# A change to a kernel

A Trainium2 kernel in Tile. Each change is traced through the code before it is run; then its result is given, and at the end why.

## The inputs

From the reference program:

~~~python
D_MODEL = 2048
BATCH = 1
SEQ = 256
DEPTH = 1
DEC_BATCH = 8
DEC_SEQ = 4
PAST_LEN = 2048
PAGE_SIZE = 128
MIX_WIDTH = D_MODEL
GLA_WIDTH = MIX_WIDTH // 2
HGRN_WIDTH = MIX_WIDTH - GLA_WIDTH
GLA_HEADS = 4
GLA_DK = GLA_WIDTH // 2 // GLA_HEADS
GLA_DV = GLA_WIDTH // GLA_HEADS
GLA_RANK = 16
GLA_TAU = 16.0
HGRN_EXPAND = 128
HGRN_HEADS = HGRN_WIDTH // HGRN_EXPAND
HGRN_DI = HGRN_WIDTH // HGRN_HEADS
D_FF = ((8 * D_MODEL // 3 + 255) // 256) * 256
CHUNK = 64
EPS = 1e-6
IN_SIZES = (GLA_HEADS * GLA_DK,
            GLA_HEADS * GLA_DK,
            GLA_WIDTH,
            GLA_RANK,
            GLA_WIDTH,
            HGRN_HEADS * HGRN_EXPAND,
            HGRN_HEADS * HGRN_EXPAND,
            HGRN_WIDTH,
            HGRN_WIDTH)
IN_WIDTH = sum(IN_SIZES)
kernel_name = "hymba_gla_hgrn2_macaron_step"
_drawn_inputs = setup_inputs
def setup_inputs(seed: int = 0) -> dict:
    key = jax.random.key(seed)
    ks = jax.random.split(key, 16)
    f32 = jnp.float32
    def nrm(k, shape, scale):
        return jax.random.normal(k, shape, f32) * scale
    return {
        "x_prompt": nrm(ks[0], (BATCH, SEQ, D_MODEL), 1.0),
        "x_sample": nrm(ks[1], (DEC_BATCH, DEC_SEQ, D_MODEL), 1.0),
        "state_gla": nrm(ks[2], (DEPTH, DEC_BATCH, GLA_HEADS, GLA_DK, GLA_DV), 1.0),
        "state_hgrn": nrm(ks[3], (DEPTH, DEC_BATCH, HGRN_HEADS, HGRN_EXPAND, HGRN_DI), 1.0),
        "norm_gains": 1.0 + nrm(ks[4], (DEPTH, 6, D_MODEL), 0.02),
        "ffn1_w_in": nrm(ks[5], (DEPTH, D_MODEL, 2 * D_FF), D_MODEL ** -0.5),
        "ffn1_w_out": nrm(ks[6], (DEPTH, D_FF, D_MODEL), D_FF ** -0.5),
        "ffn2_w_in": nrm(ks[7], (DEPTH, D_MODEL, 2 * D_FF), D_MODEL ** -0.5),
        "ffn2_w_out": nrm(ks[8], (DEPTH, D_FF, D_MODEL), D_FF ** -0.5),
        "mix_w_in": nrm(ks[9], (DEPTH, D_MODEL, IN_WIDTH), D_MODEL ** -0.5),
        "gla_w_gate_up": nrm(ks[10], (DEPTH, GLA_RANK, GLA_HEADS * GLA_DK), GLA_RANK ** -0.5),
        "gla_b_gate": nrm(ks[11], (DEPTH, GLA_HEADS * GLA_DK), 0.01),
        "gla_norm": 1.0 + nrm(ks[12], (DEPTH, GLA_DV), 0.02),
        "hgrn_gamma": nrm(ks[13], (DEPTH, HGRN_HEADS * HGRN_EXPAND), 0.1),
        "hgrn_norm": 1.0 + nrm(ks[14], (DEPTH, HGRN_DI), 0.02),
        "mix_w_out": nrm(ks[15], (DEPTH, MIX_WIDTH, D_MODEL), MIX_WIDTH ** -0.5),
    }
def setup_inputs(seed=0):
    import zlib
    import numpy as np
    out = dict(_drawn_inputs(seed))
    spreads = {}
    factors = {'gla_b_gate': 8.0, 'gla_norm': 5.893, 'hgrn_norm': 5.808}
    for name, (base, spread) in spreads.items():
        noise = np.random.default_rng([zlib.crc32(name.encode()), seed]).standard_normal(out[name].shape)
        drawn = base * np.exp(spread * noise) if base else spread * noise
        out[name] = __import__('jax').numpy.asarray(drawn.astype(out[name].dtype))
    for name, factor in factors.items():
        out[name] = (out[name] * factor).astype(out[name].dtype)
    return out
~~~

## The kernel

This version passes the check below. Parts that the changes do not touch are left out, as marked.

~~~python
import math
from contextlib import ExitStack
import concourse.bass as bass
import concourse.tile as tile
from concourse import mybir
from concourse.masks import make_identity
from concourse._compat import with_exitstack
F32 = mybir.dt.float32
F32R = mybir.dt.float32r
U8 = mybir.dt.uint8
AF = mybir.ActivationFunctionType
ALU = mybir.AluOpType
PSUM = bass.MemoryType.PSUM
P = 128
TP = 256
TS = 32
T = TP + TS
NB = 8
ST = 4
D = 2048
KT = D // P
DFF = 5632
CH = 512
NCH = DFF // CH
EPS = 1e-6
LEVELS = 8
QSCALE = 128.0 ** -0.5
RAW_BUFS = 3
# ... lines 29 to 35 stand in the diff
        self.tc, self.nc, self.rawp, self.hlp = tc, tc.nc, rawp, hlp
        self.srcs, self.raws, self.parts = [], {}, {}
        self.loaded = self.split = self.used = 0
        self.extra, self.extra_units = None, ()
        self.behind = None
    def begin_extra(self, pool, units):
        self.extra, self.extra_units = pool, units
    def add(self, src):
        self.srcs.append(src)
    def load_parts(self, queues):
        raw = self.rawp.tile([P, 1024], F32, name=f"raw{self.loaded}", tag="raw")
        self.raws[self.loaded] = raw
        self.loaded += 1
        for k, queue in enumerate(queues):
            queue.dma_start(raw[:, k * 512:(k + 1) * 512], self.srcs[0][:, k, :])
            yield
    def load(self):
        i, src = self.loaded, self.srcs[self.loaded]
        raw = self.rawp.tile([P, 1024], F32, name=f"raw{i}", tag="raw")
        if isinstance(src, list):
            for c, part in src:
                w = part.shape[2]
                self.nc.sync.dma_start(raw.rearrange("p (a b) -> p a b", b=512)[:, :, c:c + w], part)
        else:
            self.nc.sync.dma_start(raw.rearrange("p (a b) -> p a b", b=src.shape[2]), src)
        self.raws[i] = raw
        self.loaded += 1
    def fill(self):
        while self.loaded < min(len(self.srcs), self.split + RAW_BUFS):
            self.load()
    def part(self):
        for _ in self.pieces(1):
            pass
    def pieces(self, n):
        i = self.split
        raw = self.raws.pop(i)
        pool = self.extra if i in self.extra_units else self.hlp
        h = pool.tile([P, 1024], F32R, name=f"wh{i}", tag="wh")
        l = pool.tile([P, 1024], F32R, name=f"wl{i}", tag="wl")
        self.parts[i] = (h, l)
        self.split += 1
        for c in range(0, 1024, 1024 // n):
            c = slice(c, c + 1024 // n)
            if i + c.start == 0 and n > 1:
                i1 = self.nc.vector.tensor_copy(h[:, c], raw[:, c]).ins
            else:
                i1 = self.nc.scalar.activation(h[:, c], raw[:, c], AF.Copy).ins
            i2 = self.nc.vector.tensor_tensor(l[:, c], raw[:, c], h[:, c].bitcast(F32), op=ALU.subtract).ins
            yield i1, i2
    def room(self):
        more = self.split in self.extra_units
        held = sum((i in self.extra_units) == more for i in range(self.used, self.split))
        return held < (2 if more else HL_BUFS)
    def ahead(self, most=99):
        if self.behind is not None:
            behind, self.behind = self.behind, None
            with ExitStack() as es:
                for ins in behind:
                    es.enter_context(self.tc.issue_after(ins))
                self.ahead(most)
            return
        self.fill()
        while self.split < len(self.srcs) and self.room() and most:
            self.part()
            self.fill()
            most -= 1
    def next(self):
        if self.used >= self.split:
            self.ahead()
        p = self.parts.pop(self.used)
        self.used += 1
        return p
def trunk_kernel(tc, *args):
    with tc.tile_pool(name="guard", bufs=1) as pool:
        span = pool.tile([P, 2, 12], F32, name="span")
        over = pool.tile([1, 1], mybir.dt.int32, name="over")
        again = trunk(tc, *args, (span, over))
        with tc.If(again > 0, preferred_fallthrough_block=True, label="again"):
            trunk(tc, *args, None)
@with_exitstack
def trunk(ctx, tc, x_prompt, x_sample, state_gla, state_hgrn, norm_gains, f1_in, f1_out, f2_in, f2_out,
# ... lines 117 to 119 left out
    V, S, G, PE = nc.vector, nc.scalar, nc.gpsimd, nc.tensor
    blockwise = guard is not None
    span, over = guard or (None, None)
    const = ctx.enter_context(tc.tile_pool(name="const", bufs=1))
# ... lines 124 to 144 left out
        ins = S.activation(out, in_, func, **kw).ins
# ... lines 146 to 149 left out
        return mmp.tile([P, 512], F32, name=name, tag="mm")
    def auxtile(name):
        return aux.tile([P, 512], F32, name=name, tag="aux")
    W = Weights(tc, rawp, hlp)
    def block_units(w, col, k0, nk, width=512):
        per = 1024 // width
        for k in range(k0, k0 + nk, per):
            W.add(w[k * P:(k + per) * P, col:col + width].rearrange("(k p) c -> p k c", p=P))
    def pair_units(w, col0, col1, nk):
        for k in range(0, nk, 2):
            W.add([(256 * i, w[k * P:(k + 2) * P, c:c + 256].rearrange("(k p) c -> p k c", p=P))
                   for i, c in enumerate((col0, col1))])
    def ffn_ops():
        ops = [("in", 0, 1)]
        for c in range(1, NCH - 1):
            ops += [("in", c, 1), ("out", c - 1, 1)]
        return ops + [("in", NCH - 1, 1), ("out", NCH - 2, 2)]
    def ffn_units(w_in, w_out):
        for kind, c, n in ffn_ops():
            if kind == "in":
                block_units(w_in, c * CH, 0, KT)
                block_units(w_in, DFF + c * CH, 0, KT)
            else:
                for o in range(4):
                    block_units(w_out, o * 512, 4 * c, 4 * n)
    HORDER = [("hfq", 0), ("hi", 0), ("hfq", 1), ("hi", 1), ("hfq", 2), ("hfq", 3)]
    def wider(n):
        return {i for i in range(n - 44, n + 4) if i // 2 % 3 == (n + 2) // 2 % 3}
    ffn_units(f1_in[0], f1_out[0])
    mixer_start = len(W.srcs)
    mi = mix_in[0]
    for g in range(2):
        pair_units(mi, 256 * g, 512 + 256 * g, KT)
        block_units(mi, 1024 + 512 * g, 0, KT)
    for kind, g in HORDER:
        if kind == "hi":
            block_units(mi, 5136 + 512 * g, 0, KT)
        else:
            pair_units(mi, 4112 + 256 * g, 3088 + 256 * g, KT)
    for col in (2064, 2576, 6160, 6672):
        block_units(mi, col, 0, KT)
    for o in range(4):
        block_units(mix_out[0], o * 512, 0, KT)
    ffn2_start = len(W.srcs)
    ffn_units(f2_in[0], f2_out[0])
    ident = const.tile([P, P], F32, name="ident")
    make_identity(nc, ident)
    onesD = const.tile([P, P], F32, name="onesD")
    G.memset(onesD, 1.0 / D)
    epst = const.tile([P, 1], F32, name="epst")
    G.memset(epst, EPS)
    gate = const.tile([P, 3], F32, name="gate")
    prm = const.tile([P, 111], F32, name="prm")
    hg1 = const.tile([P, 2 * KT], F32, name="hg1")
    lb = const.tile([P, 8], F32, name="lb")
    omlb = const.tile([P, 8], F32, name="omlb")
    AHEAD = 4
    UPDATED = 8
    EARLY = 4
    x = [xpool.tile([P, T], F32, name=f"x{k}") for k in range(KT)]
    y = [xpool.tile([P, T], F32, name=f"y{k}") for k in range(KT)]
    xh = [xpool.tile([P, T], F32R, name=f"xh{k}") for k in range(KT)]
    xl = [xpool.tile([P, T], F32R, name=f"xl{k}") for k in range(KT)]
    rt = xpool.tile([P, T], F32, name="rt")
    rp = xpool.tile([P, T], F32, name="rp")
    acc = xpool.tile([P, T], F32, name="acc")
    def gain(i, k):
        return prm[:, i * KT + k:i * KT + k + 1]
    def split_to(parts, src, col):
        i1 = S.activation(parts[0], src, AF.Copy, scale=col).ins
        i2 = V.scalar_tensor_tensor(parts[1], src, col, parts[0].bitcast(F32), op0=ALU.mult, op1=ALU.subtract).ins
        return i1, i2
    def split_x(gi, k):
        return split_to((xh[k], xl[k]), x[k], gain(gi, k))
    first = ExitStack()
    ldp = first.enter_context(tc.tile_pool(name="ld", bufs=4, side="right"))
    stage = ldp.tile([96, P], F32, name="stage", bufs=1)
    stage2 = ldp.tile([P, P], F32, name="stage2", bufs=1)
    xins = [ldp.tile([P, 3, 512], F32, name=f"xin{s}", tag="xin") for s in range(4)]
    def load_prompt(c0, c1):
# ... lines 230 to 251 stand in the diff
    G.dma_start(stage2[12:14, :], gla_norm.rearrange("o (k p) -> (o k) p", p=P))
    G.dma_start(stage2[14:15, :], hgrn_norm)
    warm = auxtile("warm")
    for _ in range(WARM):
        last = PE.transpose(warm[:, 0:P], ident, ident).ins
# ... lines 257 to 263 stand in the diff
        for t in range(2):
            PE.transpose(tp[:, t * P:(t + 1) * P], xins[s][:, t, c], ident)
        first.last = PE.transpose(tp[:, TP:TP + P], xins[s][:, 2, c], ident).ins
        if k == 0:
            i1, i2 = split_to((xh[k], xl[k]), tp[:, 0:T], gain(0, k))
            return S.activation(x[k], tp[:, 0:T], AF.Copy).ins, i2
        if k < 4:
            V.tensor_copy(x[k], tp[:, 0:T])
            return split_to((xh[k], xl[k]), tp[:, 0:T], gain(0, k))
        if k % 2:
            S.activation(x[k], tp[:, 0:T], AF.Copy)
# ... lines 275 to 281 stand in the diff
                es.enter_context(tc.issue_after(i))
            chain["pin"] = f(*args)
    pieces = W.pieces(2)
    after((), lambda: next(pieces))
    after((), x_tile, 0)
    with tc.issue_after(first.last):
        for _ in range(WARM // 4):
            PE.transpose(warm[:, 0:P], ident, ident)
    made = []
# ... lines 291 to 297 stand in the diff
            pieces = W.pieces(2)
            after((), lambda: next(pieces))
            after(made[-1:], x_tile, 3)
            after((), lambda: next(pieces))
            after(made[-1:], x_tile, 4)
            W.behind = chain["pin"]
        elif k + 3 < KT:
            after(made[-1:], x_tile, k + 3)
        return chain["pin"]
    def prm2():
# ... lines 308 to 315 stand in the diff
        V.tensor_tensor(lb, gam, lb, op=ALU.subtract)
        act(lb, lb, AF.Exp)
        V.reciprocal(omlb, lb)
        V.tensor_tensor(omlb, lb, omlb, op=ALU.mult)
        V.tensor_tensor(lb, omlb, omlb, op=ALU.subtract)
        V.tensor_scalar(omlb, lb, -1.0, 1.0, op0=ALU.mult, op1=ALU.add)
    def sq_add(src, k, pool=0, late=KT, n=KT):
        sq = acc if k == 0 else sqp.tile([P, T], F32, name="sq", tag="sq")
        if k < late:
            ins = S.activation(sq, src, AF.Square).ins
        else:
            ins = V.tensor_tensor(sq, src, src, op=ALU.mult).ins
        if 0 < k < n:
            (G if k < pool else V).tensor_tensor(acc, acc, sq, op=ALU.add)
        return sq, ins
    def mean_cols(ms, parts, c0, c1, start):
        for i, part in enumerate(parts):
            for t, toks in enumerate(part):
                ins = PE.matmul(ms[:, c0 + t:c0 + t + 1], toks, onesD[:, 0:1], start=start and i + t == 0,
                                stop=i == len(parts) - 1, skip_group_check=True).ins
        rc = colp.tile([P, c1 - c0], F32, name="rc", tag="rc")
        act(rc, ms[:, c0:c1], AF.Sqrt, bias=epst)
        V.reciprocal(rc, rc)
        return rc, ins
    def spread(rc, name):
        ps = auxtile(name)
        for t in range(3):
            eye = ident if t < 2 else ident[:, P - TS:P]
            PE.matmul(ps[:, t * P:min(t * P + P, T)], rc[:, t:t + 1].broadcast_to([P, P]), eye, start=t == 0,
                      stop=True, skip_group_check=True)
        return ps
    def rstd(dst, parts, name):
        ms = auxtile(name)
        for i, part in enumerate(parts):
            PE.matmul(ms[:, 0:T], onesD, part, start=i == 0, stop=i == len(parts) - 1)
        act(dst, ms[:, 0:T], AF.Sqrt, bias=epst)
        return V.reciprocal(dst, dst).ins
    class PreNorm:
        def __init__(self, name, update, ahead, made=None):
            self.name, self.update, self.ahead, self.late, self.made = name, update, ahead, [], made
        def tick0(self, k):
            if k + self.ahead < KT:
                self.split = self.update(k + self.ahead)
        def tick1(self, k):
            if k < 8:
                with tc.issue_after(self.split[0]), tc.issue_after(self.split[1]):
                    for j in (2 * k, 2 * k + 1):
                        sq_add(x[j], j)
            if k == 9:
                ins = rstd(rt, (acc,), self.name)
                behind = [G.memset(gate[:, 0:1], 0.0).ins, V.tensor_copy(gate[:, 1:2], epst).ins,
                          S.activation(gate[:, 2:3], epst, AF.Copy).ins]
                with ExitStack() as es:
                    for i in behind:
                        order(i, ins)
                        es.enter_context(tc.issue_after(i))
                    for f in self.late:
                        f()
    class Fill:
        def __init__(self, pool, name, gains, gnext):
            self.gnext, self.name = gnext, name
            self.gains = pool.tile([P, EARLY], F32, name=f"{name}g")
            V.tensor_tensor(self.gains, gains[:, 0:EARLY], prm[:, gnext * KT:gnext * KT + EARLY], op=ALU.mult)
            self.tiles = [[[pool.tile([P, T], F32R, name=f"{name}{n}{p}{k}") for p in "hl"] for k in range(EARLY)]
                          for n in "xy"]
        def old(self):
            for k in range(EARLY):
                split_to(self.tiles[0][k], x[k], gain(self.gnext, k))
        def new(self, k):
            if k < EARLY:
                split_to(self.tiles[1][k], y[k], self.gains[:, k:k + 1])
        def products(self, mm, ps):
            self.ps = auxtile(self.name)
            n = 0
            for dst, parts in ((ps, self.tiles[0]), (self.ps[:, 0:T], self.tiles[1])):
                for k in range(EARLY):
                    for ready in mm(dst, k, parts[k], dst is not ps and k == EARLY - 1):
                        with ExitStack() as es:
                            if n >= 2:
                                es.enter_context(tc.issue_after(self.mean))
                            ready()
                        n += 1
                        if n == 8:
                            self.go()
        def scaled(self):
            self.sum = sqp.tile([P, T], F32, name="fsum", tag="pn")
            S.activation(self.sum, self.ps[:, 0:T], AF.Copy)
            V.tensor_tensor(self.sum, self.sum, self.scale[:, 0:T], op=ALU.mult)
        def total(self, ps):
            V.tensor_tensor(self.sum, self.sum, ps, op=ALU.add)
            return self.sum
    def post_norm(gcol, gnext, lasts, name, fill):
        parts = [[sq[:, c:c + P] for c in (0, P, T - P)] for sq in (acc, *(sq for sq, _ in lasts))]
        rc, fill.mean = mean_cols(auxtile(name), parts, 0, 3, True)
        with tc.issue_after(lasts[-1][1]):
            W.ahead(1)
        def update(k):
            V.tensor_tensor(y[k], y[k], fill.scale[:, 0:T], op=ALU.mult)
            ins = V.scalar_tensor_tensor(x[k], y[k], gcol(k), x[k], op0=ALU.mult, op1=ALU.add).ins
            return *split_x(gnext, k), ins
        def go():
            fill.scale = spread(rc, name + "s")
            for k in range(UPDATED):
                with ExitStack() as es:
                    if k == 1:
                        es.enter_context(tc.issue_after(ins[2]))
                    ins = update(k)
                if k == AHEAD:
                    W.behind = ins[:1]
        fill.go = go
        return update
    def block(name, nk, rhs, evac, width=512, tick=None, tail=1, hold=False, most=99, fill=None, made=None):
        nf, per = width // P, 1024 // width
        nu = nk // per
        ps = [mmtile(f"{name}_{f}") for f in range(nf)]
        ws = [W.next() for _ in range(EARLY // per)] if fill else []
        def mm3(dst, w, f, k, parts, start, stop):
            c = (k % per) * width + f * P
# ... lines 434 to 441 stand in the diff
                        made.append(ins)
        if fill:
            fill.products(lambda dst, k, parts, stop: mm3(dst, ws[k // per], 0, k, parts, k == 0, stop), ps[0][:, 0:T])
        for u in range(nu - tail):
            w = ws.pop(0) if ws else W.next()
            for k in range(u * per, (u + 1) * per):
                for f in range(nf):
                    mm(w, f, k)
                if tick is not None:
                    tick(k)
            W.ahead(most)
            if fill and u == 5:
                fill.scaled()
        ws = [W.next() for _ in range(tail)]
        for f in range(nf):
            for k in range((nu - tail) * per, nk):
                mm(ws[k // per - (nu - tail)], f, k)
            evac(f, fill.total(ps[f][:, 0:T]) if fill and f == 0 else ps[f][:, 0:T])
        for k in range((nu - tail) * per, nk):
            if tick is not None:
                tick(k)
        if not hold:
            W.ahead()
    def xrhs(k):
        return xh[k], xl[k]
    def ffn(tag, gcol, gnext, pn, before, fill=None):
        final = gnext is None
        border = []
        with ExitStack() as pools:
            fp = pools.enter_context(tc.tile_pool(name=f"ffn{tag}", bufs=2))
            hid, final_tiles = {}, []
            def do_in(c):
                hh = fp.tile([P, 4, T], F32R, name=f"hh{tag}_{c}", tag="hh")
                hl = fp.tile([P, 4, T], F32R, name=f"hl{tag}_{c}", tag="hl")
                hid[c] = (hh, hl)
                gs = []
                def gate(g):
                    def run():
                        V.tensor_tensor(g, g, rt, op=ALU.mult)
                        act(g, g, AF.Silu)
                    return run
                def ev_gate(f, ps):
                    g = fp.tile([P, T], F32, name="g", tag="g", bufs=6)
                    gs.append(g)
                    if c == 0:
                        V.tensor_copy(g, ps)
                        pn.late.append(gate(g))
                    else:
                        V.tensor_tensor(g, ps, rt, op=ALU.mult)
                        act(g, g, AF.Silu)
                def ev_up(f, ps):
                    u = fp.tile([P, T], F32, name="u", tag="u", bufs=3)
                    V.tensor_tensor(u, ps, rt, op=ALU.mult)
                    V.tensor_tensor(u, u, gs[f], op=ALU.mult)
                    S.activation(hh[:, f, :], u, AF.Copy)
                    V.tensor_tensor(hl[:, f, :], u, hh[:, f, :].bitcast(F32), op=ALU.subtract)
                if c == 0:
                    block(f"gate{tag}_0", KT, xrhs, ev_gate, tick=pn.tick0, most=1 if final else 99, fill=fill,
                          made=pn.made)
                    before.close()
                    if not final:
                        border.append(Border(mixer_start, hg1, gnext))
                else:
                    block(f"gate{tag}_{c}", KT, xrhs, ev_gate)
                if final and c == 0:
                    last_pool()
                block(f"up{tag}_{c}", KT, xrhs, ev_up, tick=pn.tick1 if c == 0 else None)
            lasts, zs = [], []
            def last_pool():
                zp = pools.enter_context(tc.tile_pool(name="last", bufs=1, side="right", reuse_waits="tile"))
                for n, w in (("z", D), ("x", X_EARLY * P)):
                    final_tiles.append((zp.tile([P, 2, w], F32, name=f"{n}T"), zp.tile([P, D // 4], F32, name=f"{n}S"),
                                        zp.tile([P, 4, P], F32, name=f"{n}g")))
            def by_token(src, k, dst, _, group):
                tp = auxtile("tp_f")
                for t in range(2):
                    PE.transpose(tp[:, t * P:(t + 1) * P], src[:, t * P:(t + 1) * P], ident)
                S.activation(dst[:, :, k * P:(k + 1) * P], tp[:, 0:TP].rearrange("p (t c) -> p t c", c=P), AF.Copy)
            def samples(j, _, dst, group):
                tp = auxtile("tp_s")
                PE.transpose(tp[:, 0:P], group[:, j, :], ident)
                S.activation(dst[:, j * P:(j + 1) * P], tp[:, 0:P], AF.Copy)
            def do_out(c, n):
# ... lines 525 to 528 left out
                if end:
                    act_set(AF.Sqrt)
                    if not final:
                        border[0].fill.old()
                for o in range(4):
                    def ev(f, ps):
# ... lines 535 to 539 left out
                        if end:
# ... lines 541 to 544 left out
                            if not final:
                                border[0].fill.new(k)
# ... lines 547 to 574 left out
        return post_norm(gcol, gnext, lasts, f"post{tag}", border[0].fill), border[0]
    def finish(last, rest, zt, xt):
        (zT, zS, _), (xT, xS, _) = zt, xt
        ms = auxtile("postf")
        rc, _ = mean_cols(ms, [[sq[:, t * P:(t + 1) * P] for t in range(2)] for sq in (acc, last)], 0, 2, True)
        four = []
        for sq in (acc, last):
# ... lines 582 to 610 left out
        with tc.issue_after(scale(*banks.pop(0))):
# ... lines 612 to 616 left out
        V.scalar_tensor_tensor(zS, zS, rcs, xS, op0=ALU.mult, op1=ALU.add)
# ... lines 618 to 621 left out
    def mixer(pn, border):
        with ExitStack() as mx:
# ... lines 624 to 656 left out
            def block_masks():
                m = sp[0].tile([P, 3 * P], F32, name="mf", tag="Qv", bufs=1)
                G.memset(m, 1.0)
                for c in (0, 2 * P):
                    G.affine_select(m[:, c:c + P], m[:, c:c + P], pattern=[[1, P]], compare_op=ALU.is_ge, fill=0.0,
# ... lines 662 to 666 left out
                G.affine_select(m4, m4, pattern=[[-ST, NB], [0, ST]], compare_op=ALU.is_ge, fill=0.0, base=0,
                                channel_multiplier=1)
                G.affine_select(m4, m4, pattern=[[ST, NB], [1, ST]], compare_op=ALU.is_ge, fill=0.0, base=0,
# ... lines 670 to 676 left out
            def setup():
# ... lines 678 to 694 left out
                V.tensor_tensor(a32[:, :, 0:16], araw, prm[:, 2 * KT:3 * KT].unsqueeze(2).broadcast_to([P, KT, 16]),
# ... lines 696 to 707 left out
                V.tensor_scalar(hgain, prm[:, 108:111], -0.5, None, op0=ALU.mult)
# ... lines 709 to 726 left out
                return (gp.tile([P, 2, 512], F32, name=f"V{nm}", tag="V"), vs32[-1],
                        gp.tile([96, 512], F32R, name=f"Vs{nm}", tag="Vs"))
# ... lines 729 to 762 left out
            def scan(d, Vt, V32, Vs, gla, ytile0, s0, sp_out, ss_out):
# ... lines 764 to 896 left out
                def out(a):
                    vc = Vt[:, :, a * dv:(a + 1) * dv]
                    po, ss = auxtile("o"), auxtile("os")
                    for j in range(nv):
                        vj = vc[:, :, j * P:(j + 1) * P]
                        c0, c1, c2 = j * TP, j * TP + P, (j + 1) * TP
                        PE.matmul(po[:, c0:c1], vj[:, 0, :], Dg[:, 0, a, :], start=j == 0, stop=True, skip_group_check=True)
                        PE.matmul(po[:, c1:c2], vj[:, 0, :], X[:, a, :], start=False, stop=False, skip_group_check=True)
                        PE.matmul(po[:, c1:c2], vj[:, 1, :], Dg[:, 1, a, :], start=False, stop=True, skip_group_check=True)
                        c0 = TP + j * TS
                        PE.matmul(ss[:, c0:c0 + TS], V32[:, a * dv + j * P:a * dv + (j + 1) * P], Ds[:, a, :],
# ... lines 908 to 954 left out
                def inter_b(a):
                    for j in range(nv):
                        c0 = TP + j * TS
                        PE.matmul(pos[a][1][:, c0:c0 + TS], its[0][:, j * P:(j + 1) * P], sel, start=False, stop=True,
# ... lines 959 to 1264 left out
            def tick(k=None):
                due = list(later)
# ... lines 1267 to 1273 left out
            def step(k):
                if k is not None and gens and gens[0][2] and k < SCAN_LAG:
# ... lines 1276 to 1285 left out
            def ev_gla(d, first):
                def ev(f, ps):
                    dst = d["q"][:, f, :] if f < 2 else d["k"][:, f - 2, :]
                    scale = QSCALE if f < 2 else 1.0
                    if first:
# ... lines 1291 to 1301 left out
            def gla_decay(d, g):
                for f in range(2):
# ... lines 1304 to 1307 left out
                    V.tensor_scalar(z, zp[:, 0:T], prm[:, 96 + a:97 + a], None, op0=ALU.add)
# ... lines 1309 to 1332 left out
            for g in range(2):
                d = group_tiles(f"g{g}")
                block(f"qk{g}", KT, xrhs, ev_gla(d, g == 0), tick=tick if g else pn.tick0, most=99 if g else 1,
                      fill=None if g else border.fill)
# ... lines 1337 to 1350 left out
            for kind, g in HORDER:
# ... lines 1352 to 1359 left out
                for j in list(ds):
# ... lines 1361 to 1409 left out
        border = Border(ffn2_start, prm[:, 3 * KT:], 4)
        border.fill.old()
        for o in range(4):
            def ev(f, ps):
# ... lines 1414 to 1416 left out
                border.fill.new(k)
# ... lines 1418 to 1420 left out
        return post_norm(lambda k: gain(3, k), 4, lasts, "postm", border.fill), border
    class Border:
        def __init__(self, n, gains, gnext):
            self.pools = ExitStack()
            W.begin_extra(self.pools.enter_context(tc.tile_pool(name=f"hx{gnext}", bufs=2, side="right")), wider(n))
            self.fill = Fill(self.pools.enter_context(tc.tile_pool(name=f"fl{gnext}", bufs=1, side="right")),
                             f"fill{gnext}", gains, gnext)
    pn = PreNorm("pre1", turn, 0, made)
    pn.late.append(prm2)
    u, border = ffn(1, lambda k: hg1[:, k:k + 1], 2, pn, first)
# ... lines 1431 to 1433 left out
    ffn(2, lambda k: hg1[:, KT + k:KT + k + 1], None, PreNorm("pre3", u, UPDATED), border.pools, border.fill)
    return guard and nc.values_load(over[0:1, 0:1], min_val=0, max_val=1)
_INS = ["x_prompt", "x_sample", "state_gla", "state_hgrn", "norm_gains", "ffn1_w_in", "ffn1_w_out", "ffn2_w_in",
# ... lines 1437 to 1467 left out
~~~

## The check

Each version is built for the chip and then run in the instruction-level simulator with its race detector on. The run must end, and the outputs must be finite and agree with the reference within bounds. A version can fail by a data race, a semaphore race, a deadlock, NaN or inf, wrong values, a read of memory that it has not written, or a refusal by the build. The simulator fills memory that was never written with NaN and refuses most reads of bytes that still belong to an earlier tile. Tile gives a tile its slot at its first write; tiles of one tag take their slots in the order in which the code first writes them, while other ready work may be reordered; a deadlock over slots is found when the kernel is built.

## Change 1, to the kernel above

~~~diff
--- before.py
+++ after.py
@@ -29,7 +29,7 @@
 HL_BUFS = 4
 SCAN_LAG = 4
 X_EARLY = 8
-WARM = 12
+WARM = 10
 SPAN = 60.0
 class Weights:
     def __init__(self, tc, rawp, hlp):
@@ -230,22 +230,24 @@
         s = c0 // 512
         nc.sync.dma_start(xins[s][:, 0:2, c0 - s * 512:c1 - s * 512],
                           x_prompt[0, :, c0:c1].rearrange("(t p) c -> p t c", p=P))
-    def load_sample(s):
-        nc.sync.dma_start(xins[s][0:TS, 2, :], x_sample[:, :, s * 512:(s + 1) * 512].rearrange("b t c -> (b t) c"))
-    for xin in xins:
-        V.memset(xin[:, 2, :], 0.0)
+    def load_sample(c0, c1):
+        s = c0 // 512
+        V.memset(xins[s][:, 2, c0 - s * 512:c1 - s * 512], 0.0)
+        nc.sync.dma_start(xins[s][0:TS, 2, c0 - s * 512:c1 - s * 512],
+                          x_sample[:, :, c0:c1].rearrange("b t c -> (b t) c"))
     unit = W.load_parts((S, nc.sync))
     S.dma_start(stage, norm_gains.rearrange("o g (k p) -> (o g k) p", p=P))
     load_prompt(0, P)
     next(unit)
-    load_sample(0)
+    load_sample(0, P)
     load_prompt(P, 4 * P)
+    load_sample(P, 4 * P)
     next(unit)
     for s in range(1, 4):
         if s < RAW_BUFS:
             W.load()
         load_prompt(s * 512, (s + 1) * 512)
-        load_sample(s)
+        load_sample(s * 512, (s + 1) * 512)
     G.memset(stage2, 0.0)
     G.dma_start(stage2[0:4, :], gla_b.rearrange("o (k p) -> (o k) p", p=P))
     G.dma_start(stage2[4:12, :], hgrn_gamma.rearrange("o (k p) -> (o k) p", p=P))
@@ -257,7 +259,7 @@
     tp = auxtile("tp_prm")
     with tc.issue_after(last):
         PE.transpose(tp[:, 0:96], stage, ident[0:96, 0:96])
-    V.tensor_copy(prm[:, 0:96], tp[:, 0:96])
+    prm1 = V.tensor_copy(prm[:, 0:96], tp[:, 0:96]).ins
     def x_tile(k):
         s, c = k // 4, slice(k % 4 * P, (k % 4 + 1) * P)
         tp = auxtile(f"tp_x{k}")
@@ -275,7 +277,7 @@
         else:
             V.tensor_copy(x[k], tp[:, 0:T])
         return split_x(0, k)
-    chain = {"pin": ()}
+    chain = {"pin": (prm1,)}
     def after(ins, f, *args):
         with ExitStack() as es:
             for i in (*chain["pin"], *ins):
@@ -291,7 +293,6 @@
     def turn(k):
         nonlocal pieces
         if k == 0:
-            after(made[:1], x_tile, 1)
             after((), lambda: next(pieces))
             after(made[-1:], x_tile, 2)
         elif k == 1:
@@ -308,8 +309,8 @@
         tp = auxtile("tp_prm2")
         PE.transpose(tp[:, 0:P], stage2, ident)
         V.tensor_copy(prm[:, 96:111], tp[:, 0:15])
-    V.tensor_scalar(hg1[:, 0:KT], prm[:, 16:32], 0.5, None, op0=ALU.mult)
-    V.tensor_scalar(hg1[:, KT:], prm[:, 80:96], 0.5, None, op0=ALU.mult)
+        V.tensor_scalar(hg1[:, 0:KT], prm[:, 16:32], 0.5, None, op0=ALU.mult)
+        V.tensor_scalar(hg1[:, KT:], prm[:, 80:96], 0.5, None, op0=ALU.mult)
     def lower_bounds():
         gam = prm[:, 100:108]
         V.tensor_tensor(lb, gam, gam, op=ALU.max)
@@ -434,8 +435,17 @@
             yield lambda: PE.matmul(dst, w[0][:, c:c + P], parts[0], start=start, stop=False)
             yield lambda: PE.matmul(dst, w[0][:, c:c + P], parts[1], start=False, stop=False)
             yield lambda: PE.matmul(dst, w[1][:, c:c + P], parts[0], start=False, stop=stop)
+        def first_row(w):
+            rows = [list(mm3(ps[f][:, 0:T], w, f, 0, rhs(0), True, False)) for f in range(nf)]
+            made.extend(row[0]().ins for row in rows)
+            after(made[-1:], x_tile, 1)
+            with tc.issue_after(first.last):
+                made.extend(row[i]().ins for i in (1, 2) for row in rows)
         def mm(w, f, k):
-            if not fill or f or k >= EARLY:
+            if made is not None and k == 0:
+                if f == 0:
+                    first_row(w)
+            elif not fill or f or k >= EARLY:
                 for ready in mm3(ps[f][:, 0:T], w, f, k, rhs(k), k == 0, k == nk - 1):
                     ins = ready().ins
                     if made is not None:
~~~

### Trace

1. The diff in order.
 - `WARM` 12 to 10: the count of warm-up transposes into the aux tile `warm`.
 - `load_sample` takes columns `c0:c1`, and the zeroing of `xins[s][:, 2, ...]` moves inside it, on Vector. Calls become (0,128), (128,512), then one per `s` = 1..3.
 - `prm1` names the Vector copy into `prm[:, 0:96]`, and `chain["pin"]` starts as `(prm1,)`.
 - `turn(0)` loses `x_tile, 1`.
 - The two writes of `hg1` (columns 0:16 and 16:32) move from top level into the body of `prm2`.
 - `block` gains `first_row`, and `mm` calls it for `k == 0` when `made is not None`.

2. `WARM`. The loop `for _ in range(WARM)` runs 10 times and leaves `last` bound. `WARM // 4` is 2 instead of 3. Each transpose writes `warm[:, 0:P]`, which nothing printed reads as data. This closes.

3. Are all bytes of the `xin` tiles written before `x_tile` transposes them? For s = 0, prompt columns 0:128 then 128:512 fill rows t = 0, 1. The sample half `[:, 2, 0:128]` and `[:, 2, 128:512]` is zeroed on 128 partitions, then partitions 0..31 are overwritten by DMA. For s = 1, 2, 3 the range is c0 - 512s = 0 to 512, so the whole row is zeroed. The DMA destination is [32, w] and the source `x_sample[:, :, c0:c1]` rearranged is [8·4, w], w being 128, 384 or 512. The memset comes before the DMA in the code, on the same tile, so the write-after-write dependence is tracked. Four tiles of tag `xin` sit in 4 slots, and each gets its first write from `load_prompt`, in order 0, 1, 2, 3. Every byte is covered.

4. Can `prm1` in the pin form a cycle? `prm1` needs `tp[:, 0:96]`, which needs `stage` (the scalar queue's DMA), `ident` and the warm-up transposes. None of these needs a weight piece. `after((), lambda: next(pieces))` now puts the first Vector `tensor_copy` of `h` behind `prm1`, and `x_tile(0)` reads `gain(0, 0)` from `prm` anyway. The edges point one way, so there is no wait in a circle.

5. `first_row`. For gate1_0, `nf` = 512/128 = 4, `per` = 2, and `fill` is None. At u = 0, k = 0, f = 0 the call is `first_row(w)`. `rows` is four lists of three lambdas. `row[0]()` issues four matmuls with start=True, one into each of four separate mm tiles. Then `x_tile(1)` is traced behind `made[-1]`. Then comes i = 1 for all four rows, then i = 2 for all four, under `issue_after(first.last)`, where `first.last` is the last transpose of `x_tile(1)`. For f = 1, 2, 3 the outer test holds and nothing is issued, so no product is doubled. Each bank receives high·high, high·low, low·high once, and start is set only on its first product. By the Trainium skill's PSUM page, the first matmul clears the bank's bits and later ones add; the rows use different banks, so interleaving harms nothing.

6. Does x tile 1 exist before k = 1 reads `xh[1]`, `xl[1]`? The code traces `x_tile(1)` inside k = 0, before `mm(w, f, 1)`. `turn(0)` then makes tile 2 behind `made[-1]`, which exists, since 12 instructions were appended. For k = 1 the `elif` branch goes to `mm3` as before, because `not fill` is true. At k = 15, `stop` is k == nk - 1 through `mm`, unchanged. For blocks without `made`, the first test is false and the old condition is kept. Could x_tile(1) starve the aux tiles? Its tile `tp_x1` comes after `tp_x0` and before `tp_x2`, the same order of allocation as before. This place closes.

7. Who writes `hg1`, and when, relative to each read? The only printed writes are now
 `V.tensor_scalar(hg1[:, 0:KT], prm[:, 16:32], ...)` and its twin for `hg1[:, KT:]`, inside `prm2`. `prm2` is not called where it is defined. It is put in a list: `pn.late.append(prm2)`. The list is run by `for f in self.late: f()` in `tick1`, under `if k == 9`. For this `pn`, `tick1` is passed only as `tick=pn.tick1 if c == 0 else None` to `block(f"up{tag}_{c}", ...)`.

8. The first read of `hg1`. The call `ffn(1, lambda k: hg1[:, k:k + 1], 2, pn, first)` has gnext = 2, so `final` is False. In `do_in(0)` the order is: `block("gate1_0", ..., tick=pn.tick0)`, `before.close()`, `border.append(Border(mixer_start, hg1, gnext))`, and only afterwards `block("up1_0", ..., tick=pn.tick1)`. `Border.__init__` constructs `Fill(..., gains, gnext)` at once, and `Fill.__init__` emits
 `V.tensor_tensor(self.gains, gains[:, 0:EARLY], prm[:, gnext * KT:gnext * KT + EARLY], op=ALU.mult)`.
 With EARLY = 4 that reads `hg1[:, 0:4]` and `prm[:, 32:36]`.

9. Could `tick0` call `prm2` earlier? `tick0` only does `self.split = self.update(k + self.ahead)`, that is `turn(k)`, and the printed lines of `turn` make x tiles and weight pieces. Could scheduling move the write ahead of the read? Dependences follow the code's order: the read is traced first and the write later, so the edge is write-after-read and holds the write back. Before the diff the two `tensor_scalar` lines stood at top level, ahead of `ffn`; the move removes exactly that. Other reads (`gcol(k)` in `post_norm`, and `hg1[:, KT + k]` in the last ffn) come after k = 9 of `up1_0` and see written bytes.

10. Effect of the read. `hg1` is a `const` tile of 32 columns with no write before this instruction, so the read has no producer. It either is refused as a read of a tile not yet written or takes NaN from fresh memory. Through `self.gains` it would reach `split_to(self.tiles[1][k], ...)` and the mixer's first products. The read itself is the earlier event.

11. Weighing. The loads, the pin, the warm-up and `first_row` all close. The fault of step 8 is met on every schedule, because the trace order fixes it: `Fill` for border 2 reads `hg1[:, 0:4]` before `prm2` writes it. The forecast is a read of memory never written; NaN in an output is the second way it might be reported.

Verdict before the run: it reads memory that it has not written, or goes out of bounds (chance of passing: 3 in 100).

### Result

The version read memory that it had not written, or went out of bounds.

~~~text
RuntimeError: Attempt to read data for sbuf tensor hg1_95 (id: 13) accessed memory that's uninitialized
~~~

## Trying a fix

Steps 8 to 10 found this: `hg1_95` is the `hg1` tile, uninitialized where `Fill` reads `hg1[:, 0:4]`. A repair can write columns 0:16 before that read; writing them just ahead of `Border` keeps them deferred. Columns 16:32, read only later, can stay in `prm2`.

~~~diff
--- before.py
+++ after.py
@@ -310,5 +310,4 @@
         PE.transpose(tp[:, 0:P], stage2, ident)
         V.tensor_copy(prm[:, 96:111], tp[:, 0:15])
-        V.tensor_scalar(hg1[:, 0:KT], prm[:, 16:32], 0.5, None, op0=ALU.mult)
         V.tensor_scalar(hg1[:, KT:], prm[:, 80:96], 0.5, None, op0=ALU.mult)
     def lower_bounds():
@@ -511,4 +510,5 @@
                     before.close()
                     if not final:
+                        V.tensor_scalar(hg1[:, 0:KT], prm[:, 16:32], 0.5, None, op0=ALU.mult)
                         border.append(Border(mixer_start, hg1, gnext))
                 else:
~~~

The write now precedes `Fill` in the code, so the read depends on it. Its source, `prm[:, 16:32]`, comes from `prm1`. The branch is reached once, in the first `ffn`, and the write needs no new tile. The second half is written at k = 9 of `up1_0`, before the last `ffn` reads it. The remaining risk is an ordering fault in `first_row` or the loads that the early stop hid; it looks small. Chance of passing: 89 in 100.

The patched version passed the check.

The run confirms that with columns 0:16 written ahead of `Border` the check passes; the patched version was not run on a chip. The patch cures the fault by a real write-before-read order. It gives up the first write's deferral to k = 9; the second stays in `prm2`. By the code, top level, where both writes stood, would also do (not run with the rest of this change). "reached once" holds for each `trunk`, which `trunk_kernel` traces twice.

## Why change 1 failed

The deciding rule is how Tile tracks accesses: a dependence follows trace order, so a write traced later cannot feed an earlier read. Before the change both writes stood at top level, ahead of `ffn`. By the code a chip would be harmed: stale SBUF bytes become `self.gains`, scale the `y` splits and enter the mixer's first products (not run).

The trace in hindsight. Steps 7 and 8 decided it, and both hold. Step 9 rightly excluded an earlier call through `tick0` and any rescue by scheduling. The counts hold: 10 // 4 = 2, four rows of three products give 12 entries in `made`, and 2 * 16 = 32 columns. The result settles step 10's open choice: the read was refused, and NaN was not what was reported. The patched version keeps the new loads, the `prm1` pin and `first_row`, and its pass agrees with steps 2 to 6 for the check.

To carry over. When the write of a tile moves into a deferred callback, find where that callback is run and compare its place in trace order with every reader that needs the write, including constructors that emit instructions as soon as the object is built.
